# A change to a kernel

A Trainium2 kernel in raw Bass for eight cores. Each change is traced through the code before it is run; then its result is given, and at the end why.

## The inputs

From the reference program:

~~~python
D_MODEL = 1024
BATCH = 8
SEQ = 2048
DEPTH = 2
DEC_BATCH = 128
DEC_SEQ = 8
PAST_LEN = 16384
D_MIX = D_MODEL
D_A = D_MIX // 2
A_HEADS = 8
A_HEAD_DIM = D_A // A_HEADS
CHUNK = 128
D_B = D_MIX // 4
CONV_B = 31
D_C = D_MIX - D_A - D_B
CONV_C = 3
D_IN = 2 * D_A + 2 * D_B + 3 * D_C
D_FF = 4 * D_MODEL
EPS = 1e-6
def setup_inputs(seed: int = 0) -> dict:
    key = jax.random.key(seed)
    ks = jax.random.split(key, 24)
    nrm = lambda k, shp, sc: jax.random.normal(k, shp, jnp.float32) * sc
    return {
        "x_prompt": nrm(ks[0], (BATCH, SEQ, D_MODEL), 1.0),
        "x_sample": nrm(ks[1], (DEC_BATCH, DEC_SEQ, D_MODEL), 1.0),
        "state_conv_b": nrm(ks[2], (DEPTH, DEC_BATCH, CONV_B - 1, D_B), 0.5),
        "state_conv_c": nrm(ks[3], (DEPTH, DEC_BATCH, CONV_C - 1, D_C), 0.5),
        "norm1_g": 1.0 + nrm(ks[4], (DEPTH, D_MODEL), 0.02),
        "w_in": nrm(ks[5], (DEPTH, D_MODEL, D_IN), D_MODEL ** -0.5),
        "a_ln_g": 1.0 + nrm(ks[6], (DEPTH, D_A), 0.02),
        "a_ln_b": nrm(ks[7], (DEPTH, D_A), 0.02),
        "a_ws": nrm(ks[8], (DEPTH, A_HEADS, CHUNK, CHUNK), CHUNK ** -0.5),
        "a_bias": 1.0 + nrm(ks[9], (DEPTH, A_HEADS, CHUNK), 0.02),
        "b_conv_w": nrm(ks[10], (DEPTH, CONV_B, D_B), CONV_B ** -0.5),
        "b_conv_b": nrm(ks[11], (DEPTH, D_B), 0.02),
        "b_ln_g": 1.0 + nrm(ks[12], (DEPTH, D_B), 0.02),
        "b_ln_b": nrm(ks[13], (DEPTH, D_B), 0.02),
        "c_conv_w": nrm(ks[14], (DEPTH, CONV_C, D_C), CONV_C ** -0.5),
        "w_out": nrm(ks[15], (DEPTH, D_MIX, D_MODEL), D_MIX ** -0.5),
        "norm2_g": 1.0 + nrm(ks[16], (DEPTH, D_MODEL), 0.02),
        "w_ff1": nrm(ks[17], (DEPTH, D_MODEL, D_FF), D_MODEL ** -0.5),
        "w_ff2": nrm(ks[18], (DEPTH, D_FF, D_MODEL), D_FF ** -0.5),
        "norm_f_g": 1.0 + nrm(ks[19], (D_MODEL,), 0.02),
    }
~~~

## The kernel

This version passes the check below. Parts that the changes do not touch are left out, as marked.

~~~python
import numpy as np
from contextlib import ExitStack
import concourse.bass as bass
import concourse.mybir as mybir
from concourse.bass_utils import run_bass_kernel_spmd
F32 = mybir.dt.float32
BF16 = mybir.dt.bfloat16
AF = mybir.ActivationFunctionType
ALU = mybir.AluOpType
D = 1024
DA = 512
DB = 256
# ... lines 13 to 15 left out
L = 2
TP = 2048
TS = 128
T = TP + TS
# ... lines 20 to 22 left out
NM = 18
PIECES = [(0, 0, 2), (0, 2, 4), (0, 6, 6), (0, 12, 5), (1, 0, 6), (1, 6, 6), (1, 12, 5)]
NK = len(PIECES)
FLY = [p[0] for p in PIECES]
FT0 = [p[1] for p in PIECES]
NTF = [p[2] for p in PIECES]
NBLK = 4
# ... lines 30 to 34 left out
def ly(m):
    return m // 9
def isamp(m):
    return m % 9 == 8
def nt(m):
    return 1 if isamp(m) else 2
def TI(m):
    return 17 * (m // 9) + 2 * (m % 9)
def tile0(m):
    return 2 * (m % 9)
def halos(m):
    return m + 1 - m // 9
def qn1(m):
    return 0 if m == 0 else 2 * m - 1
def qn2(m):
    return 2 * m + 2 if m < NM - 1 else 2 * NM - 1
NSEQ = [nt(0)] + [n for m in range(NM) for n in ([nt(m + 1)] if m + 1 < NM else []) + [nt(m)]]
def NC(q):
    return sum(NSEQ[:q])
def groups1(k):
    n = NTF[k]
    return [(0, n)] if n <= 2 else [(0, (n + 1) // 2), ((n + 1) // 2, n // 2)]
# ... lines 57 to 77 left out
    return sum(1 for i in range(k + 1) if t < NTF[i])
# ... lines 79 to 92 left out
    return sum(NTF[i] for i in range(k) if FLY[i] == L - 1) + t
# ... lines 94 to 106 left out
        units = stage_units(k)
# ... lines 108 to 116 left out
def units_at(m, pos):
    return PLACE.get(m * len(POS) + POS.index(pos), [])
class Sems:
    pass
def build_nc():
    nc = bass.Bass("TRN2", target_bir_lowering=False)
    def din(name, shape):
        return nc.dram_tensor(name, list(shape), F32, kind="ExternalInput").ap()
    def dout(name, shape):
        return nc.dram_tensor(name, list(shape), F32, kind="ExternalOutput").ap()
# ... lines 127 to 135 left out
    b_conv_w = din("b_conv_w", [L, 31, DB])
    b_conv_b = din("b_conv_b", [L, DB])
    b_ln_g = din("b_ln_g", [L, DB])
    b_ln_b = din("b_ln_b", [L, DB])
    c_conv_w = din("c_conv_w", [L, 3, DC])
    w_out = din("w_out", [L, D, D])
    norm2_g = din("norm2_g", [L, D])
    w_ff1 = din("w_ff1", [L, D, DFF])
    w_ff2 = din("w_ff2", [L, DFF, D])
    norm_f_g = din("norm_f_g", [D])
    y_o = dout("y", [T, D])
    ncbp_o = dout("ncb_p", [L, 30, DB])
    nccp_o = dout("ncc_p", [L, 2, DC])
    ncbs_o = dout("ncb_s", [L, NQ * 30, DB])
    nccs_o = dout("ncc_s", [L, NQ * 2, DC])
# ... lines 151 to 157 stand in the diff
    with ExitStack() as es:
        def sb(name, shape, dt):
            return es.enter_context(nc.sbuf_tensor(name, list(shape), dt))
        def sem(name):
            return es.enter_context(nc.semaphore(name))
        Win = sb("Win", [128, 8, DIN], BF16)
        Wout = sb("Wout", [128, 8, D], BF16)
        W = [sb("W%d" % i, [128, 8, 512], BF16) for i in range(4)]
        XF = sb("XF", [128, 6, D], F32)
        h2T = sb("h2T", [128, 6, 8, 128], BF16)
        aT = sb("aT", [128, 8, 768], BF16)
        XM = [sb("XM%d" % i, [128, 2, D], F32) for i in range(2)]
# ... lines 170 to 176 stand in the diff
        CX = sb("CX", [128, 2, 258], F32)
        acc = sb("acc", [128, 2, 256], F32)
        tcp = sb("tcp", [128, 512], F32)
        th = sb("th", [128, 512], F32)
        wsT = sb("wsT", [128, 8, 128], BF16)
        BD = sb("BD", [128, 8, 128], BF16)
        BB = sb("BB", [128, 4, 128], F32)
        ident = sb("ident", [128, 128], F32)
        cA = sb("cA", [128, 128], F32)
        cB = sb("cB", [128, 36], F32)
        GS = sb("GS", [128, 2, NQ, 38], F32)
# ... lines 188 to 194 stand in the diff
        nst = sb("nst", [128, 2, 3, 2], F32)
        vst = sb("vst", [128, 2, 10], F32)
        yst = sb("yst", [128, 2, 10], F32)
        fst = sb("fst", [128, 2, 3], F32)
        ps = [es.enter_context(nc.psum_tensor("ps%d" % i, [128, 512], F32)) for i in range(8)]
        rl = [rlt[:, i * 384:(i + 1) * 384] for i in range(3)]
# ... lines 201 to 210 stand in the diff
        wsT1 = XF[:, 2, 0:512].bitcast(BF16).rearrange("p (h s) -> p h s", h=8)
        BD1 = XF[:, 2, 512:1024].bitcast(BF16).rearrange("p (h s) -> p h s", h=8)
# ... lines 213 to 241 left out
        S = Sems()
        S.cst = sem("cst")
        S.wm = [sem("wm0"), sem("wm1")]
        S.bias = [sem("bias0"), sem("bias1")]
        S.win = [sem("win%d" % i) for i in range(7)]
        S.wout = sem("wout")
        S.w = [sem("w%d" % i) for i in range(4)]
        S.xml = [sem("xml0"), sem("xml1")]
        S.lnl = sem("lnl")
        S.hst = sem("hst")
        S.gfl = sem("gfl")
        S.h2l = [sem("h2l0"), sem("h2l1")]
        S.gb = [sem("gb0"), sem("gb1")]
        S.xfl = [sem("xfl%d" % i) for i in range(6)]
        S.setl = sem("setl")
        S.xms = [sem("xms0"), sem("xms1")]
        S.hds = sem("hds")
        S.xfs = [sem("xfs%d" % i) for i in range(6)]
        S.spill = sem("spill")
        S.sto = sem("sto")
        S.stp = sem("stp")
        S.ovs = sem("ovs")
        S.consts = sem("consts")
        S.selm = sem("selm")
        S.tril = sem("tril")
        S.p_cst = sem("p_cst")
        S.d_cst = sem("d_cst")
        S.p_ws = sem("p_ws")
        S.a_ws = sem("a_ws")
        S.p_sel = sem("p_sel")
        S.a_sel = sem("a_sel")
        S.p_bd = sem("p_bd")
        S.d_bd = sem("d_bd")
        S.p_rs = sem("p_rs")
        S.d_bb = sem("d_bb")
        S.p_hl = sem("p_hl")
        S.a_hl = sem("a_hl")
        S.a_sq = sem("a_sq")
# ... lines 280 to 287 stand in the diff
        S.p_a = sem("p_a")
        S.p_v = sem("p_v")
        S.p_u = sem("p_u")
        S.p_b = sem("p_b")
        S.p_sp = sem("p_sp")
        S.a_tcp = sem("a_tcp")
        S.a_th = sem("a_th")
        S.a_gv = sem("a_gv")
        S.a_u = sem("a_u")
        S.d_cxh = sem("d_cxh")
        S.d_cx = sem("d_cx")
        S.d_gh = sem("d_gh")
        S.d_g = sem("d_g")
        S.d_cc = sem("d_cc")
        S.d_yc = sem("d_yc")
        S.d_vs = sem("d_vs")
        S.o_vr = sem("o_vr")
        S.d_vn = sem("d_vn")
        S.d_vo = sem("d_vo")
        S.d_mix = sem("d_mix")
        S.d_ya = sem("d_ya")
        S.d_tap = sem("d_tap")
        S.p_ct = sem("p_ct")
        S.d_ys = sem("d_ys")
        S.o_yr = sem("o_yr")
        S.d_yt = sem("d_yt")
        S.p_yb = sem("p_yb")
        S.a_yb = sem("a_yb")
        S.p_wo = sem("p_wo")
        S.d_wo = sem("d_wo")
        S.a_sc = sem("a_sc")
        S.p_st = sem("p_st")
        S.a_st = sem("a_st")
        S.p_sp8 = sem("p_sp8")
        S.a_sp8 = sem("a_sp8")
        S.p_f1 = sem("p_f1")
        S.a_rl = sem("a_rl")
        S.a_f = sem("a_f")
        S.p_f2 = sem("p_f2")
        S.d_x = sem("d_x")
        S.a_zs = sem("a_zs")
        S.o_ze = sem("o_ze")
        S.o_zr = sem("o_zr")
        S.d_y = sem("d_y")
        NHL = 5
        NSS = 5
# ... lines 334 to 338 left out
        def sync_engine(sp):
            def load_x(m):
                s = m % 2
                if m >= 2:
                    sp.wait_ge(S.xms[s], 16 * (m // 2))
                    sp.wait_ge(S.d_xn, NC(qn2(m - 2) + 1))
                if m == 10:
                    sp.wait_ge(S.d_vo, 3)
                t0, n = tile0(m), nt(m)
# ... lines 348 to 356 left out
                if isamp(m):
                    sp.dma_start(out=XM[s][:, 1, 0:512], in_=a_ln_g[ly(m):ly(m) + 1, :].partition_broadcast(128)).then_inc(S.lnl, 16)
                    sp.dma_start(out=XM[s][:, 1, 512:1024], in_=a_ln_b[ly(m):ly(m) + 1, :].partition_broadcast(128)).then_inc(S.lnl, 16)
            def load_hist(m):
# ... lines 361 to 363 left out
                l = ly(m)
# ... lines 365 to 370 left out
            def store_x(m):
                s, t0, n = m % 2, tile0(m), nt(m)
                sp.wait_ge(S.d_wo, 2 * TI(m + 1))
# ... lines 374 to 390 stand in the diff
            def load_xf(k):
                if k == 0:
# ... lines 393 to 395 left out
                for t in range(NTF[k]):
                    if k > 0 and slotuse(t, k - 1) > 0:
                        sp.wait_ge(S.xfs[t], 16 * slotuse(t, k - 1))
                    r = (FT0[k] + t) * 128
                    sp.dma_start(out=XF[:, t, :], in_=xm[FLY[k]][r:r + 128, :]).then_inc(S.xfl[t], 16)
            def store_tile(k, t):
                r = (FT0[k] + t) * 128
                if FLY[k] < L - 1:
# ... lines 404 to 408 left out
            def units(us):
                for (k, b, kind, i) in us:
                    if kind == 1 and b == NBLK - 1 and i == n1u(k) - 1 and k + 1 < NK and len(groups1(k + 1)) > 1:
                        load_h2(k + 1, 0)
                    if kind == 2 and b == NBLK - 1 and i >= NTF[k]:
                        store_tile(k, i - NTF[k])
                        if i == 2 * NTF[k] - 1 and k + 1 < NK:
                            load_xf(k + 1)
# ... lines 417 to 423 left out
            def reload():
                sp.wait_ge(S.spill, 16 * 3)
                sp.wait_ge(S.p_sp, 2 * 9)
                sp.wait_ge(S.d_ya, 2 * 9)
# ... lines 428 to 435 left out
            def store_states(l):
                n = NSS * l
                for s4 in range(4):
                    sp.wait_ge(S.a_st, n + s4 + 1)
                    sp.dma_start(out=ncbs_o[l, s4 * 120:(s4 + 1) * 120, :], in_=so[0:120, s4, :]).then_inc(S.sto, 16)
                sp.wait_ge(S.a_st, n + 5)
# ... lines 442 to 451 left out
            for l in range(L):
                sp.dma_start(out=Wm[l][:, :, :], in_=a_ws[l].rearrange("h t s -> t h s")).then_inc(S.wm[l], 16)
                for hh in range(8):
# ... lines 455 to 460 stand in the diff
            load_gb(0, 1)
            def second_norm(m):
                store_h(m)
                k = ending(m)
                if k is not None:
                    if k == 0 or len(groups1(k)) == 1:
                        load_h2(k, 0)
                    if len(groups1(k)) > 1:
                        load_h2(k, 1)
            for m in range(NM):
                load_hist(m)
                if m == 8:
                    sp.wait_ge(S.d_xn, NC(qn1(8) + 1))
                    load_gb(1, 0)
                if m == 10:
                    sp.wait_ge(S.d_xn, NC(qn2(8) + 1))
# ... lines 477 to 483 left out
                for pos in ("N2", "A5", "A6", "A7", "A8"):
                    units(units_at(m, pos))
# ... lines 486 to 492 stand in the diff
                    sp.dma_start(out=gfb[:], in_=norm_f_g.unsqueeze(0).partition_broadcast(128)).then_inc(S.gfl, 16)
                if m == 8:
                    reload()
                if isamp(m):
                    store_prompt_states(ly(m))
                for pos in ("K", "C1", "C2"):
                    units(units_at(m, pos))
# ... lines 500 to 502 left out
                if isamp(m):
                    store_states(ly(m))
                units(units_at(m, "D"))
# ... lines 506 to 512 left out
            sp.wait_ge(S.sto, 16 * NSS * L)
            sp.wait_ge(S.stp, 16 * 2 * L)
            sp.wait_ge(S.ovs, 16 * L)
        def tensor_engine(pe):
            def proj(m, b, j, off):
                n = 128 * nt(m)
                col = WCOL[j][0] + off
                ins = None
                for k in range(8):
                    ins = pe.matmul(ps[b][:, (off // 128) % 2 * n:((off // 128) % 2 + 1) * n], lhsT=Win[:, k, col:col + 128],
                                    rhs=hT[:, k, :n], start=(k == 0), stop=(k == 7))
# ... lines 524 to 530 stand in the diff
                proj(m, 5, 0, 128).then_inc(S.p_g, 1)
            def a2(m):
                pe.wait_ge(S.win[1], 32 * (ly(m) + 1))
                if m > 0:
                    pe.wait_ge(S.d_ya, 2 * m)
                proj(m, 6, 1, 0)
                proj(m, 6, 1, 128).then_inc(S.p_a, 1)
            def a3(m):
                pe.wait_ge(S.win[2], 32 * (ly(m) + 1))
                if m > 0:
                    pe.wait_ge(S.d_wo, 2 * TI(m))
                proj(m, 4, 2, 0)
                proj(m, 4, 2, 128).then_inc(S.p_c, 1)
            def a4(m):
                pe.wait_ge(S.win[3], 32 * (ly(m) + 1))
# ... lines 546 to 548 left out
            def av(m, tt):
                if tt == 0:
                    pe.wait_ge(S.win[4], 32 * (ly(m) + 1))
# ... lines 552 to 554 left out
                for k in range(8):
                    ins = pe.matmul(ps[4 + tt][:], lhsT=hT[:, k, tt * 128:(tt + 1) * 128], rhs=Win[:, k, 512:1024], start=(k == 0),
                                    stop=(k == 7))
                ins.then_inc(S.p_v, 1)
# ... lines 559 to 568 stand in the diff
                pe.wait_ge(S.win[6], 32 * (ly(m) + 1))
                pe.wait_ge(S.a_gv, TI(m) + 1)
                proj(m, 4, 6, 0)
                proj(m, 4, 6, 128).then_inc(S.p_b, 1)
            def spatial(m):
                pe.wait_ge(S.d_vn, TI(m + 1))
# ... lines 575 to 580 left out
                R = BD if isamp(m) else wsT
                for i in range(2):
                    if i == 0:
                        pe.wait_ge(S.a_gv, TI(m + 1))
                        pe.wait_ge(S.d_cx, m + 1)
                    else:
                        pe.wait_ge(S.a_u, 2 * m + 1)
                    for blk in (2 * i, 2 * i + 1):
                        for tt in range(nt(m)):
                            o = (blk % 2) * 256 + tt * 128
                            for h2 in range(2):
                                h = 2 * blk + h2
# ... lines 593 to 632 stand in the diff
                ins.then_inc(S.p_sp8, 1)
                pe.wait_ge(S.a_sp8, 2 * l + 1)
                for c in range(2):
                    ins = pe.transpose(ps[4][0:2, c * 128:(c + 1) * 128], CX[:, c, 256:258], ident[:])
# ... lines 637 to 646 stand in the diff
                    ins.then_inc(S.p_ct, 1)
# ... lines 648 to 653 stand in the diff
                    pe.wait_ge(S.a_sp8, 2 * (ly(m) + 1))
                for c in range(2):
                    for tt in range(nt(m)):
                        ins = pe.transpose(ps[4][:, c * n + tt * 128:c * n + (tt + 1) * 128], yt[:, tt, c * 128:(c + 1) * 128], ident[:])
                    ins.then_inc(S.p_yb, 1)
            def wo(m):
                pe.wait_ge(S.wout, 64 * (ly(m) + 1))
                pe.wait_ge(S.d_yc, m + 1)
                pe.wait_ge(S.d_ya, 2 * (m + 1))
                pe.wait_ge(S.a_yb, 2 * (m + 1))
                for tt in range(nt(m)):
                    for half in range(2):
                        if tt == 0 and half == 1 and m + 1 < NM:
                            pe.wait_ge(S.a_th, m + 2)
                        if tt == 1 and half == 0 and m + 1 < NM:
                            pe.wait_ge(S.d_g, m + 2)
# ... lines 670 to 673 left out
            def states(m):
                n = NSS * ly(m)
                pe.wait_ge(S.a_sc, 4 * (ly(m) + 1))
                pe.wait_ge(S.d_yt, TI(m + 1))
                if m + 1 < NM:
                    pe.wait_ge(S.d_g, m + 2)
                for s4 in range(4):
                    if s4 >= 2:
                        pe.wait_ge(S.a_st, n + s4 - 1)
                    for c in range(2):
                        ins = pe.transpose(ps[6 + s4 % 2][0:120, c * 128:(c + 1) * 128], [tcp, th][c][:, s4 * 120:(s4 + 1) * 120], ident[:])
                    ins.then_inc(S.p_st, 1)
                pe.wait_ge(S.a_st, n + 3)
                for c in range(2):
                    ins = pe.transpose(ps[6][0:32, c * 128:(c + 1) * 128], [tcp, th][c][:, 480:512], ident[:])
                ins.then_inc(S.p_st, 1)
            def setup(l):
# ... lines 691 to 695 left out
                for hg in range(2):
                    for j in range(4):
                        ins = pe.transpose(ps[2 + hg][:, j * 128:(j + 1) * 128], Wm[l][:, hg * 4 + j, :], ident[:])
# ... lines 699 to 705 stand in the diff
                                        stop=True)
                    ins.then_inc(S.p_sel, 1)
# ... lines 708 to 719 left out
            def f1(k, b, i):
                u = b1(k) + b * n1u(k) + i
                uh, j, hc = unit1(k, b, i)
                t0, n_t = groups1(k)[j]
# ... lines 724 to 730 stand in the diff
                    pe.wait_ge(S.a_sel, 4)
                    pe.wait_ge(S.d_bb, 8)
                n = 128 * n_t
                for c in range(8):
                    ins = pe.matmul(ps[u % 2][:, 0:n], lhsT=W[uh][:, c, hc % 4 * 128:(hc % 4 + 1) * 128], rhs=h2T[:, t0:t0 + n_t, c, :],
# ... lines 736 to 751 left out
            def units(us):
                for (k, b, kind, i) in us:
                    if kind == 1:
# ... lines 755 to 766 stand in the diff
                if m == 0:
                    setup(0)
                a3(m)
                units(units_at(m, "A3"))
                a4(m)
# ... lines 772 to 779 stand in the diff
                if nt(m) == 2:
                    av(m, 1)
# ... lines 782 to 785 left out
                units(units_at(m, "A8"))
                a9(m)
# ... lines 788 to 795 stand in the diff
                units(units_at(m, "A1"))
                if m + 1 < NM:
                    a2(m + 1)
                units(units_at(m, "A2"))
                hist(m)
                if isamp(m):
# ... lines 802 to 808 left out
                if isamp(m):
                    states(m)
# ... lines 811 to 823 stand in the diff
                ins.then_inc(S.a_sq, 1)
# ... lines 825 to 849 stand in the diff
                if m > 0:
                    act.wait_ge(S.d_yc, m)
                act.activation(out=th[:, :n], in_=ps[5][:, :n], func=AF.Tanh, scale=0.5).then_inc(S.a_th, 1)
            def a3(m):
                n = 256 * nt(m)
# ... lines 855 to 858 left out
                if m == 9:
                    act.wait_ge(S.p_st, NSS)
                act.activation(out=tcp[:, :n], in_=ps[4][:, :n], func=AF.Copy).then_inc(S.a_tcp, 1)
            def av(m, tt):
                act.wait_ge(S.p_v, TI(m) + tt + 1)
                if m > 0:
                    act.wait_ge(S.d_vn, TI(m))
                if m == 9:
                    act.wait_ge(S.ovs, 16)
                act.activation(out=gv[:, tt, :], in_=ps[4 + tt][:], func=AF.Gelu_apprx_tanh).then_inc(S.a_gv, 1)
            def au(m, j):
# ... lines 870 to 876 stand in the diff
                i = hl_of(m)
                if i is None:
                    return
                act.wait_ge(S.p_hl, hl_count(m) + 1)
                for c in range(2):
                    if i < 4:
                        act.activation(out=GS[:, c, i * 4:(i + 1) * 4, 0:30],
                                       in_=ps[4][:, c * 128:c * 128 + 120].rearrange("p (q t) -> p q t", q=4), func=AF.Copy,
                                       scale=2.0).then_inc(S.a_hl, 1)
                    else:
                        act.activation(out=CXS[:, c, :, 0:2], in_=q3(ps[4][:, c * 128:c * 128 + 32]), func=AF.Copy).then_inc(S.a_hl, 1)
            def c2(m):
                n = 128 * nt(m)
                if m > 0:
                    act.wait_ge(S.p_wo, 2 * TI(m))
                if m == 9:
                    act.wait_ge(S.sto, 16 * NSS)
                act.wait_ge(S.p_yb, 2 * m + 2)
                for c in range(2):
                    act.activation(out=cat[:, 4 + c, :n], in_=ps[4][:, c * n:(c + 1) * n], func=AF.Silu, scale=blg(ly(m), c),
# ... lines 897 to 903 stand in the diff
                act.activation(out=xnf[0:2, 256:512], in_=ps[4][0:2, 0:256], func=AF.Copy).then_inc(S.a_sp8, 1)
            def states(m):
                n = NSS * ly(m)
                act.wait_ge(S.p_yb, 2 * (m + 1))
                act.wait_ge(S.d_g, min(m + 2, NM))
                act.wait_ge(S.d_cx, m + 1)
                act.wait_ge(S.p_wo, 2 * TI(m + 1))
                for c in range(2):
                    act.activation(out=q3([tcp, th][c][:, 0:480]), in_=GS[:, c, :, 8:38], func=AF.Copy).then_inc(S.a_sc, 1)
                    act.activation(out=q3([tcp, th][c][:, 480:512]), in_=CXS[:, c, :, 8:10], func=AF.Copy).then_inc(S.a_sc, 1)
                for s4 in range(4):
                    act.wait_ge(S.p_st, n + s4 + 1)
                    act.activation(out=so[0:120, s4, :], in_=ps[6 + s4 % 2][0:120, 0:256], func=AF.Copy, scale=0.5
                                   ).then_inc(S.a_st, 1)
                act.wait_ge(S.p_st, n + 5)
                act.activation(out=hst[0:32, :], in_=ps[6][0:32, 0:256], func=AF.Copy).then_inc(S.a_st, 1)
            def setup(l):
                for hg in range(2):
                    act.wait_ge(S.p_ws, 2 * l + hg + 1)
                    act.activation(out=WSL[l][:, hg * 4:(hg + 1) * 4, :], in_=ps[2 + hg][:].rearrange("p (c t) -> p c t", c=4),
                                   func=AF.Copy).then_inc(S.a_ws, 1)
                for hg in range(2):
# ... lines 926 to 928 left out
                    act.activation(out=tmx[hg], in_=ps[hg][0:8, :], func=AF.Copy).then_inc(S.a_sel, 1)
# ... lines 930 to 942 left out
            def square(k, b, i):
                u = b1(k) + b * n1u(k) + i
                uh, j, hc = unit1(k, b, i)
                t0, n_t = groups1(k)[j]
                if uh == 0 and hc == 0 and k + b > 0:
                    pk, pb = (k, b - 1) if b > 0 else (k - 1, NBLK - 1)
                    act.wait_ge(S.p_f2, b2(pk) + (pb * 2 + 1) * NTF[pk] + min(t0 + n_t, NTF[pk]))
                act.wait_ge(S.a_rl, u + 1)
                act.activation(out=aT[:, hc, t0 * 128:(t0 + n_t) * 128], in_=rl[u % 3][:, :128 * n_t], func=AF.Square).then_inc(S.a_f, 1)
# ... lines 952 to 961 left out
            def units(us):
                for (k, b, kind, i) in us:
                    if kind == 1:
                        f1(k, b, i)
# ... lines 966 to 972 stand in the diff
                    setup(0)
                a3(m)
                units(units_at(m, "A3"))
# ... lines 976 to 983 stand in the diff
                if nt(m) == 2:
                    av(m, 1)
# ... lines 986 to 990 left out
                    n1s(m + 1)
# ... lines 992 to 999 stand in the diff
                units(units_at(m, "A1"))
                units(units_at(m, "A2"))
                hist(m)
                if isamp(m):
# ... lines 1004 to 1008 left out
                if isamp(m):
                    states(m)
                units(units_at(m, "D"))
# ... lines 1012 to 1018 stand in the diff
            taps = [0]
            def tap(m):
                l = ly(m)
                n = 128 * nt(m)
                i = taps[0] - 62 * m
                k, c = i // 2, i % 2
                if isamp(m):
# ... lines 1026 to 1028 left out
                if i == 0:
                    dve.wait_ge(S.d_g, m + 1)
                    if isamp(m):
# ... lines 1032 to 1034 left out
                    if m > 0:
                        dve.wait_ge(S.p_ct, TI(m))
# ... lines 1037 to 1046 left out
            def norm_x(m, q, i):
                dve.wait_ge(S.o_rs, q + 1)
                dve.wait_ge(S.gb[i], 16 * (ly(m) + 1))
                for tt in range(nt(m)):
                    dve.scalar_tensor_tensor(out=xn[:, tt, :], in0=XM[m % 2][:, tt, :], scalar=nst[:, q % 2, 2, tt:tt + 1], in1=gb[i][:],
                                             op0=ALU.mult, op1=ALU.mult).then_inc(S.d_xn, 1)
# ... lines 1053 to 1074 left out
            def glu(m):
# ... lines 1076 to 1080 left out
                else:
                    dve.wait_ge(S.d_g, m)
# ... lines 1083 to 1095 left out
                ins.then_inc(S.d_g, 1)
# ... lines 1097 to 1104 left out
            def convc(m):
# ... lines 1106 to 1112 left out
                dve.wait_ge(S.d_g, m + 1)
                if m == 9:
                    dve.wait_ge(S.p_st, NSS)
                for k in range(3):
                    for c in range(2):
                        i = 6 * m + 2 * k + c
                        if isamp(m):
# ... lines 1120 to 1128 left out
            def vnorm(m):
                for tt in range(nt(m)):
                    v = TI(m) + tt
# ... lines 1132 to 1138 stand in the diff
                    l = ly(m)
                    x = XM[m % 2][:, 1, :]
# ... lines 1141 to 1147 left out
            def yc(m):
                n = 128 * nt(m)
                dve.wait_ge(S.p_b, m + 1)
                dve.wait_ge(S.d_cc, 6 * (m + 1))
                if m > 0:
                    dve.wait_ge(S.p_wo, 2 * TI(m))
                if m == 9:
                    dve.wait_ge(S.sto, 16 * NSS)
                dve.tensor_tensor(out=cat[:, 6:8, :n], in0=ps[4][:, 0:2 * n].rearrange("p (c t) -> p c t", c=2), in1=accC[:, :, :n],
                                  op=ALU.mult).then_inc(S.d_yc, 1)
            def ya(m):
                l = ly(m)
                n = 128 * nt(m)
                dve.wait_ge(S.a_u, 2 * (m + 1))
# ... lines 1162 to 1165 left out
                for i in range(2):
                    p = ps[5 + i]
                    dve.wait_ge(S.p_sp, 2 * m + i + 1)
# ... lines 1169 to 1179 left out
                    dve.tensor_tensor(out=cat[:, 2 * i:2 * i + 2, :n], in0=p[:].rearrange("p (c t) -> p c t", c=2)[:, :, :n],
                                      in1=uT[:, 2 * i:2 * i + 2, :n], op=ALU.mult).then_inc(S.d_ya, 1)
            def ystat(m):
                dve.wait_ge(S.p_ct, TI(m + 1))
                for tt in range(nt(m)):
                    dve.bn_stats(out=yst[:, tt, 0:6], in_=ps[7][:, tt * 256:(tt + 1) * 256]).then_inc(S.d_ys, 1)
                for tt in range(nt(m)):
                    dve.wait_ge(S.d_ys, 2 * TI(m) + m + tt + 1)
                    dve.bn_aggr(out=yst[:, tt, 6:8], in_=yst[:, tt, 0:6]).then_inc(S.d_ys, 1)
                n = nt(m)
                dve.wait_ge(S.d_ys, 2 * TI(m + 1) + m)
                dve.tensor_scalar(out=yst[:, 0:n, 8], in0=yst[:, 0:n, 7], scalar1=EPS, scalar2=None, op0=ALU.add).then_inc(S.d_ys, 1)
            def ynorm(m):
                dve.wait_ge(S.o_yr, m + 1)
                dve.wait_ge(S.d_cx, m + 1)
                for tt in range(nt(m)):
                    dve.tensor_scalar(out=yt[:, tt, :], in0=ps[7][:, tt * 256:(tt + 1) * 256], scalar1=yst[:, tt, 6:7],
                                      scalar2=yst[:, tt, 9:10], op0=ALU.subtract, op1=ALU.mult).then_inc(S.d_yt, 1)
            def wo(m):
                for tt in range(nt(m)):
                    for half in range(2):
# ... lines 1201 to 1203 left out
                        dve.tensor_tensor(out=x, in0=ps[4 + 2 * tt + half][:], in1=x, op=ALU.add).then_inc(S.d_wo, 1)
# ... lines 1205 to 1230 left out
            def units(us, m, fill=4):
                for (k, b, kind, i) in us:
                    if kind == 2:
                        f2(k, b, i)
                        if FLY[k] == L - 1 and b == NBLK - 1:
                            if i > NTF[k]:
                                final(k, i - NTF[k] - 1)
                            if i == 2 * NTF[k] - 1:
                                final(k, NTF[k] - 1)
                    if m is not None:
                        some_taps(m, 3 if kind == 1 else 1)
                if m is not None and not us:
                    some_taps(m, fill)
# ... lines 1244 to 1298 left out
        def gpsimd_engine(pool):
# ... lines 1300 to 1328 left out
            def vpow(m):
                n = nt(m)
                pool.wait_ge(S.d_vs, 3 * TI(m + 1))
                pool.tensor_tensor(out=vst[:, 0:n, 9], in0=vst[:, 0:n, 8], in1=mhalf[:, 0:n], op=ALU.pow).then_inc(S.o_vr, 1)
            def ypow(m):
                n = nt(m)
                pool.wait_ge(S.d_ys, 2 * TI(m + 1) + m + 1)
# ... lines 1336 to 1345 left out
            def units(us):
                for (k, b, kind, i) in us:
                    B = k * NBLK + b
                    if kind == 1 and last_use(k, b, i):
                        pool.wait_ge(S.p_f1, b1(k) + b * n1u(k) + i + 1)
                        load_w(B + 1, unit1(k, b, i)[0])
                    if kind == 2 and i % NTF[k] == NTF[k] - 1:
                        pool.wait_ge(S.p_f2, b2(k) + b * 2 * NTF[k] + i + 1)
                        load_w(B + 1, 2 + i // NTF[k])
                    if kind == 2 and FLY[k] == L - 1 and b == NBLK - 1 and i >= NTF[k]:
                        final(k, i - NTF[k])
# ... lines 1357 to 1361 left out
            pool.memset(ident[:], 0.0).then_inc(S.consts, 1)
            pool.memset(mhalf[:], -0.5).then_inc(S.consts, 1)
            pool.wait_ge(S.consts, 2)
# ... lines 1365 to 1381 stand in the diff
            load_wout(0)
            tril(1)
            for m in range(NM):
                for pos in ("A3", "A4", "N2", "A5", "A6"):
                    units(units_at(m, pos))
# ... lines 1387 to 1389 left out
                if m + 1 < NM:
                    norm(qn1(m + 1), nt(m + 1))
# ... lines 1392 to 1394 left out
                units(units_at(m, "A9"))
                if m == 8:
                    pool.wait_ge(S.p_b, m + 1)
# ... lines 1398 to 1407 left out
                if m == 8:
                    pool.wait_ge(S.p_wo, 2 * TI(m + 1))
# ... lines 1410 to 1455 left out
~~~

## The check

Each version is built for the chip and then run in the instruction-level simulator with its race detector on. The run must end, and the outputs must be finite and agree with the reference within bounds. A version can fail by a data race, a semaphore race, a deadlock, NaN or inf, wrong values, a read of memory that it has not written, or a refusal by the build. The simulator fills memory that was never written with NaN and refuses most reads of bytes that still belong to an earlier tile.

## Change 1, to the kernel above

~~~diff
--- before.py
+++ after.py
@@ -151,7 +151,7 @@
     vs_o = dout("v_s", [L, TS, DA])
     xm = [nc.dram_tensor("xm%d" % i, [T, D], F32).ap() for i in range(L)]
     xf = nc.dram_tensor("xf", [T, D], F32).ap()
-    hd = [nc.dram_tensor("hd%d" % i, [17, 128, D], BF16).ap() for i in range(L)]
+    hd = [nc.dram_tensor("hd%d" % i, [T, D], BF16).ap() for i in range(L)]
     wsd = nc.dram_tensor("wsd", [128, 1024], BF16).ap()
     bdd = nc.dram_tensor("bdd", [128, 1024], BF16).ap()
     bbd = nc.dram_tensor("bbd", [128, 512], F32).ap()
@@ -170,7 +170,8 @@
         xn = sb("xn", [128, 2, D], BF16)
         gb = [sb("gb%d" % i, [128, D], F32) for i in range(2)]
         hT = sb("hT", [128, 8, 256], BF16)
-        uv = sb("uv", [128, 2, D], BF16)
+        uT = sb("uT", [128, 4, 256], BF16)
+        vn = sb("vn", [128, 2, DA], BF16)
         cat = sb("cat", [128, 8, 256], BF16)
         gv = sb("gv", [128, 2, DA], F32)
         G = sb("G", [128, 2, 286], F32)
@@ -188,7 +189,6 @@
         CXS = sb("CXS", [128, 2, NQ, 10], F32)
         gfb = sb("gfb", [128, D], F32)
         rlt = sb("rlt", [128, 3 * 384], BF16)
-        ident_bf = sb("ident_bf", [128, 128], BF16)
         hst = sb("hst", [128, 256], F32)
         ones_bf = sb("ones_bf", [128, 64], BF16)
         mhalf = sb("mhalf", [128, 2], F32)
@@ -201,10 +201,6 @@
         junk = rlt[:, 0:D]
         accC = th[:].rearrange("p (c t) -> p c t", c=2)
         xnf = xn[:].rearrange("p t d -> p (t d)").bitcast(F32)
-        psb = [p[:].bitcast(BF16) for p in ps]
-        uT = uv[:, 0, :].rearrange("p (c t) -> p c t", c=4)
-        vn = uv[:, 1, :].rearrange("p (t c) -> p t c", t=2)
-        h2s = uv[:].rearrange("p t (c n) -> p t c n", c=8)
         yt = tcp[:].rearrange("p (t c) -> p t c", t=2)
         so = cat[:].rearrange("p a b -> p (a b)").bitcast(F32).rearrange("p (s c) -> p s c", s=4)
         Wm = [XF[:, i, :].rearrange("p (h s) -> p h s", h=8) for i in range(2)]
@@ -280,8 +276,7 @@
         S.o_ne = sem("o_ne")
         S.o_rs = sem("o_rs")
         S.d_xn = sem("d_xn")
-        S.p_nt = sem("p_nt")
-        S.a_nv = sem("a_nv")
+        S.htl = sem("htl")
         S.p_c = sem("p_c")
         S.p_g = sem("p_g")
         S.p_x = sem("p_x")
@@ -374,17 +369,24 @@
                 sp.dma_start(out=xm[ly(m)][t0 * 128:(t0 + n) * 128, :].rearrange("(t p) d -> p t d", p=128), in_=XM[s][:, 0:n, :]
                              ).then_inc(S.xms[s], 16)
             def store_h(m):
-                t0, n = tile0(m), nt(m)
-                sp.wait_ge(S.a_nv, NC(qn2(m) + 1))
-                sp.dma_start(out=hd[ly(m)][t0:t0 + n].rearrange("t p f -> p t f"),
-                             in_=h2s[:, 0:n, :, :].rearrange("p t c n -> p t (c n)")).then_inc(S.hds, 16)
+                t0, n, q = tile0(m), nt(m), qn2(m)
+                sp.wait_ge(S.d_xn, NC(q + 1))
+                sp.dma_start(out=hd[ly(m)][t0 * 128:(t0 + n) * 128, :].rearrange("(t p) d -> p t d", p=128), in_=xn[:, 0:n, :]
+                             ).then_inc(S.hds, 16)
             def load_h2(k, j):
                 t0, n = groups1(k)[j]
                 if k > 0:
                     sp.wait_ge(S.p_f1, b1(k))
                 sp.wait_ge(S.hds, 16 * (group_of(FLY[k], FT0[k] + t0 + n - 1) + 1))
-                sp.dma_start(out=h2T[:, t0:t0 + n, :, :].rearrange("p t c n -> p t (c n)"),
-                             in_=hd[FLY[k]][FT0[k] + t0:FT0[k] + t0 + n].rearrange("t p f -> p t f")).then_inc(S.h2l[j], 16)
+                for t in range(t0, t0 + n):
+                    r = (FT0[k] + t) * 128
+                    sp.dma_start_transpose(out=h2T[:, t, :, :], in_=hd[FLY[k]][r:r + 128, :]).then_inc(S.h2l[j], 16)
+            def transpose_n1(m):
+                if m > 0:
+                    sp.wait_ge(S.p_b, m)
+                for tt in range(nt(m)):
+                    sp.wait_ge(S.d_xn, NC(qn1(m)) + tt + 1)
+                    sp.dma_start_transpose(out=hT[:, :, tt * 128:(tt + 1) * 128], in_=xn[:, tt, :]).then_inc(S.htl, 16)
             def load_gb(l, i):
                 src = [norm1_g, norm2_g][i]
                 sp.dma_start(out=gb[i][:], in_=src[l:l + 1, :].partition_broadcast(128)).then_inc(S.gb[i], 16)
@@ -455,6 +457,7 @@
                     blk, h2 = hh // 2, hh % 2
                     sp.dma_start(out=BBL[l][h2 * 64:(h2 + 1) * 64, blk, :],
                                  in_=a_bias[l, hh:hh + 1, :].partition_broadcast(64)).then_inc(S.bias[l], 16)
+            transpose_n1(0)
             sp.wait_ge(S.win[3], 32)
             load_x(1)
             sp.wait_ge(S.win[6], 32)
@@ -486,7 +489,10 @@
                 if isamp(m):
                     sp.wait_ge(S.d_vo, 3 * (ly(m) + 1))
                     sp.dma_start(out=vs_o[ly(m), :, :], in_=gv[:, 1, :]).then_inc(S.ovs, 16)
-                for pos in ("A9", "B", "N1", "A1", "A2"):
+                units(units_at(m, "A9"))
+                if m + 1 < NM:
+                    transpose_n1(m + 1)
+                for pos in ("B", "N1", "A1", "A2"):
                     units(units_at(m, pos))
                 if m == 0:
                     spill()
@@ -524,7 +530,7 @@
                 return ins
             def a1(m):
                 pe.wait_ge(S.win[0], 32 * (ly(m) + 1))
-                pe.wait_ge(S.a_nv, NC(qn1(m) + 1))
+                pe.wait_ge(S.htl, 16 * TI(m + 1))
                 if m > 0:
                     pe.wait_ge(S.d_ya, 2 * m - 1)
                 proj(m, 5, 0, 0)
@@ -559,10 +565,12 @@
             def au(m, j):
                 if j == 0:
                     pe.wait_ge(S.win[5], 32 * (ly(m) + 1))
+                    pe.wait_ge(S.d_g, m + 1)
                 if m > 0:
-                    pe.wait_ge(S.a_nv, NC(qn2(m - 1) + 1))
-                else:
-                    pe.wait_ge(S.d_g, 1)
+                    pe.wait_ge(S.d_wo, 2 * TI(m))
+                    pe.wait_ge(S.d_yt, TI(m))
+                    if isamp(m - 1):
+                        pe.wait_ge(S.a_st, NSS * (ly(m - 1) + 1))
                 proj(m, 6 + j, 5, j * 256)
                 proj(m, 6 + j, 5, j * 256 + 128).then_inc(S.p_u, 1)
             def a9(m):
@@ -593,40 +601,19 @@
                                 ins = pe.matmul(ps[5 + i][h2 * 64:(h2 + 1) * 64, o:o + 128],
                                                 lhsT=vn[:, tt, h * 64:(h + 1) * 64], rhs=R[:, h, :], start=True, stop=True)
                     ins.then_inc(S.p_sp, 1)
-            def norm_t(q, banks):
-                for tt in range(NSEQ[q]):
-                    pe.wait_ge(S.d_xn, NC(q) + tt + 1)
-                    for c in range(8):
-                        ins = pe.transpose(psb[banks[tt]][:, c * 128:(c + 1) * 128], xn[:, tt, c * 128:(c + 1) * 128], ident_bf[:])
-                    ins.then_inc(S.p_nt, 1)
-            def n1(m):
-                if m > 0:
-                    pe.wait_ge(S.a_u, 2 * m)
-                    pe.wait_ge(S.d_yc, m)
-                norm_t(qn1(m), NB1)
-            def n2(m):
-                pe.wait_ge(S.d_wo, 2 * TI(m + 1))
-                pe.wait_ge(S.d_yt, TI(m + 1))
-                if m + 1 < NM:
-                    pe.wait_ge(S.d_g, m + 2)
-                if isamp(m):
-                    pe.wait_ge(S.a_st, NSS * (ly(m) + 1))
-                norm_t(qn2(m), NB2)
             def hist(m):
                 i = hl_of(m)
                 if i is None:
                     return
                 n = hl_count(m)
                 pe.wait_ge(S.hst, 16 * (n + 1))
-                pe.wait_ge(S.a_nv, NC(qn1(m + 1) + 1))
+                pe.wait_ge(S.d_yc, m + 1)
                 r = 120 if i < 4 else 32
                 for c in range(2):
                     ins = pe.transpose(ps[4][:, c * 128:c * 128 + r], hst[0:r, c * 128:(c + 1) * 128], ident[0:r, 0:r])
                 ins.then_inc(S.p_hl, 1)
             def prompt_states(m):
                 l = ly(m)
-                if m + 1 < NM:
-                    pe.wait_ge(S.a_nv, NC(qn1(m + 1) + 1))
                 pe.wait_ge(S.d_yc, m + 1)
                 for c in range(2):
                     ins = pe.transpose(ps[4][0:30, c * 128:(c + 1) * 128], G[:, c, 256:286], ident[:])
@@ -637,10 +624,7 @@
                 ins.then_inc(S.p_sp8, 1)
             def c1(m):
                 pe.wait_ge(S.d_tap, 62 * (m + 1))
-                if m + 1 < NM:
-                    pe.wait_ge(S.a_nv, NC(qn1(m + 1) + 1))
-                else:
-                    pe.wait_ge(S.a_u, 2 * NM)
+                pe.wait_ge(S.a_u, 2 * (m + 1))
                 for tt in range(nt(m)):
                     for c in range(2):
                         ins = pe.transpose(ps[7][:, tt * 256 + c * 128:tt * 256 + (c + 1) * 128], acc[:, c, tt * 128:(tt + 1) * 128], ident[:])
@@ -648,6 +632,7 @@
             def c2(m):
                 n = 128 * nt(m)
                 pe.wait_ge(S.d_yt, TI(m + 1))
+                pe.wait_ge(S.d_yc, m + 1)
                 if hl_of(m) is not None:
                     pe.wait_ge(S.a_hl, 2 * (hl_count(m) + 1))
                 if isamp(m):
@@ -699,7 +684,7 @@
                     ins.then_inc(S.p_ws, 1)
                 pe.wait_ge(S.selm, 1)
                 pe.wait_ge(S.d_cst, 3)
-                pe.wait_ge(S.consts, 6)
+                pe.wait_ge(S.consts, 5)
                 for hg in range(2):
                     for j in range(4):
                         ins = pe.matmul(ps[hg][0:8, j * 128:(j + 1) * 128], lhsT=Wm[l][0:8, hg * 4 + j, 0:8], rhs=Sel, start=True,
@@ -724,7 +709,7 @@
                 if first_use(k, b, i):
                     pe.wait_ge(S.w[uh], 32 * (k * NBLK + b + 1))
                 if b == 0 and uh == 0 and hc == 0:
-                    pe.wait_ge(S.h2l[j], 16 * sum(1 for x in range(k + 1) if len(groups1(x)) > j))
+                    pe.wait_ge(S.h2l[j], 16 * sum(groups1(x)[j][1] for x in range(k + 1) if len(groups1(x)) > j))
                 if u >= 2:
                     pe.wait_ge(S.a_rl, u - 1)
                 else:
@@ -755,12 +740,10 @@
                         f1(k, b, i)
                     else:
                         f2(k, b, i)
-            NB1, NB2 = [7, 4], [6, 7]
-            pe.wait_ge(S.consts, 4)
+            pe.wait_ge(S.consts, 3)
             pe.wait_ge(S.cst, 16 * 7)
             pe.transpose(ps[0][:, 0:128], cstA, ident[:]).then_inc(S.p_cst, 1)
             pe.transpose(ps[1][:, 0:NCST], cstB[0:NCST, :], ident[0:NCST, 0:NCST]).then_inc(S.p_cst, 1)
-            n1(0)
             a1(0)
             a2(0)
             for m in range(NM):
@@ -772,8 +755,6 @@
                 if m == 0:
                     setup(1)
                 units(units_at(m, "A4"))
-                if m > 0:
-                    n2(m - 1)
                 units(units_at(m, "N2"))
                 av(m, 0)
                 units(units_at(m, "A5"))
@@ -788,8 +769,6 @@
                 units(units_at(m, "A9"))
                 spatial(m)
                 units(units_at(m, "B"))
-                if m + 1 < NM:
-                    n1(m + 1)
                 units(units_at(m, "N1"))
                 if m + 1 < NM:
                     a1(m + 1)
@@ -811,13 +790,19 @@
                 units(units_at(m, "D"))
             units(units_at(NM, "A3"))
             units(units_at(NM, "A4"))
-            n2(NM - 1)
             units(units_at(NM, "N2"))
             units(stage_units(NK - 1))
         def scalar_engine(act):
             def norm_sq(m, q):
-                if q > 0:
-                    act.wait_ge(S.p_nt, NC(q))
+                if q == qn1(m):
+                    if m >= 2:
+                        act.wait_ge(S.hds, 16 * (m - 1))
+                    elif m == 1:
+                        act.wait_ge(S.htl, 16 * TI(1))
+                elif m + 1 < NM:
+                    act.wait_ge(S.htl, 16 * TI(m + 2))
+                else:
+                    act.wait_ge(S.hds, 16 * m)
                 for tt in range(nt(m)):
                     ins = act.activation(out=xn[:, tt, :], in_=XM[m % 2][:, tt, :], func=AF.Square, scale=1.0 / 32.0,
                                          accum_out=nst[:, q % 2, 0, tt:tt + 1])
@@ -825,25 +810,11 @@
             def n1s(m):
                 act.wait_ge(S.xml[m % 2], 16 * (m // 2 + 1))
                 norm_sq(m, qn1(m))
-            def n1v(m):
-                if m > 0:
-                    act.wait_ge(S.p_b, m)
-                for tt in range(nt(m)):
-                    act.wait_ge(S.p_nt, NC(qn1(m)) + tt + 1)
-                    act.activation(out=hT[:, :, tt * 128:(tt + 1) * 128], in_=psb[[7, 4][tt]].rearrange("p (c n) -> p c n", c=8),
-                                   func=AF.Copy).then_inc(S.a_nv, 1)
             def n2s(m):
                 act.wait_ge(S.d_wo, 2 * TI(m + 1))
                 if isamp(m):
                     act.wait_ge(S.stp, 32 * (ly(m) + 1))
                 norm_sq(m, qn2(m))
-            def n2v(m):
-                act.wait_ge(S.p_sp, 2 * (m + 1))
-                act.wait_ge(S.d_ya, 2 * (m + 1))
-                for tt in range(nt(m)):
-                    act.wait_ge(S.p_nt, NC(qn2(m)) + tt + 1)
-                    act.activation(out=h2s[:, tt, :, :], in_=psb[6 + tt].rearrange("p (c n) -> p c n", c=8), func=AF.Copy
-                                   ).then_inc(S.a_nv, 1)
             def a2(m):
                 n = 256 * nt(m)
                 act.wait_ge(S.p_g, m + 1)
@@ -870,7 +841,7 @@
                 n = 128 * nt(m)
                 act.wait_ge(S.p_u, 2 * m + j + 1)
                 if m > 0:
-                    act.wait_ge(S.hds, 16 * m)
+                    act.wait_ge(S.d_ya, 2 * m)
                 act.activation(out=uT[:, 2 * j:2 * j + 2, :n], in_=ps[6 + j][:, 0:2 * n].rearrange("p (c t) -> p c t", c=2),
                                func=AF.Gelu_apprx_tanh).then_inc(S.a_u, 1)
             def hist(m):
@@ -897,7 +868,8 @@
                                    bias=blb(ly(m), c)).then_inc(S.a_yb, 1)
             def prompt_states(m):
                 l = ly(m)
-                act.wait_ge(S.p_nt, NC(qn1(min(m + 1, NM - 1)) + 1))
+                act.wait_ge(S.htl, 16 * TI(min(m + 2, NM)))
+                act.wait_ge(S.hds, 16 * m)
                 act.wait_ge(S.p_sp8, 2 * l + 1)
                 act.activation(out=xnf[0:30, 0:256], in_=ps[4][0:30, 0:256], func=AF.Copy, scale=0.5).then_inc(S.a_sp8, 1)
                 act.wait_ge(S.p_sp8, 2 * l + 2)
@@ -966,7 +938,6 @@
                     elif FLY[k] == L - 1 and b == NBLK - 1 and i >= NTF[k]:
                         final_sq(k, i - NTF[k])
             n1s(0)
-            n1v(0)
             a2(0)
             for m in range(NM):
                 if m == 0:
@@ -976,8 +947,6 @@
                 if m == 0:
                     setup(1)
                 units(units_at(m, "A4"))
-                if m > 0:
-                    n2v(m - 1)
                 units(units_at(m, "N2"))
                 av(m, 0)
                 units(units_at(m, "A5"))
@@ -992,8 +961,6 @@
                 units(units_at(m, "A8"))
                 units(units_at(m, "A9"))
                 units(units_at(m, "B"))
-                if m + 1 < NM:
-                    n1v(m + 1)
                 units(units_at(m, "N1"))
                 if m + 1 < NM:
                     a2(m + 1)
@@ -1012,7 +979,6 @@
                 n2s(m)
             units(units_at(NM, "A3"))
             units(units_at(NM, "A4"))
-            n2v(NM - 1)
             units(units_at(NM, "N2"))
             units(stage_units(NK - 1))
         def vector_engine(dve):
@@ -1132,7 +1098,7 @@
                     if tt == 0:
                         dve.wait_ge(S.o_vr, m + 1)
                         if m > 0:
-                            dve.wait_ge(S.hds, 16 * m)
+                            dve.wait_ge(S.p_sp, 2 * m)
                     dve.tensor_scalar(out=vn[:, tt, :], in0=gv[:, tt, :], scalar1=vst[:, tt, 6:7], scalar2=vst[:, tt, 9:10],
                                       op0=ALU.subtract, op1=ALU.mult).then_inc(S.d_vn, 1)
                 if isamp(m):
@@ -1365,17 +1331,15 @@
             pool.affine_select(out=ident[:], in_=ident[:], pattern=[[-1, 128]], compare_op=ALU.not_equal, fill=1.0, base=0,
                                channel_multiplier=1).then_inc(S.consts, 1)
             norm(qn1(0), 2)
-            pool.wait_ge(S.consts, 3)
-            pool.tensor_copy(out=ident_bf[:], in_=ident[:]).then_inc(S.consts, 1)
             load_win(0, (2, 3, 4, 5, 6))
             pool.memset(ones_bf[:], 1.0).then_inc(S.consts, 1)
             pool.memset(Msk, 1.0).then_inc(S.consts, 1)
-            pool.wait_ge(S.consts, 6)
+            pool.wait_ge(S.consts, 5)
             for t in range(NQ):
                 pool.tensor_copy(out=Sel[:, t * 8:(t + 1) * 8], in_=ident[0:8, 0:8])
             pool.affine_select(out=q3(Msk), in_=q3(Msk), pattern=[[-8, NQ], [0, 8]], compare_op=ALU.is_ge, fill=0.0, base=0,
                                channel_multiplier=1).then_inc(S.consts, 1)
-            pool.wait_ge(S.consts, 7)
+            pool.wait_ge(S.consts, 6)
             pool.affine_select(out=q3(Msk), in_=q3(Msk), pattern=[[8, NQ], [0, 8]], compare_op=ALU.is_ge, fill=0.0, base=7,
                                channel_multiplier=-1).then_inc(S.selm, 1)
             tril(0)
~~~

### Trace

1. Hunks in order.
- `hd` becomes `[T, D]` bf16, row layout.
- `uv` splits into `uT` and `vn`; `ident_bf`, `psb` and `h2s` go.
- Semaphores `p_nt` and `a_nv` go; `htl` comes.
- `store_h` stores `xn` itself. `load_h2` issues one `dma_start_transpose` per tile on `h2l[j]`. `transpose_n1` is new, SBUF `xn` to SBUF `hT`.
- SP calls `transpose_n1(0)` in the prologue and `transpose_n1(m + 1)` after A9.
- PE: `a1` waits on `htl`; `au`, `hist`, `prompt_states`, `c1` and `c2` get new waits; `n1`, `n2` and `norm_t` go (banks 4, 6, 7).
- `consts` counts drop by one; the `h2l` target changes.
- ScalarE: `norm_sq`, `au` and `prompt_states` waits change; `n1v` and `n2v` go.
- VectorE: `vnorm` waits on `p_sp`. Pool: the `ident_bf` copy goes.

2. Space and names. `uv` held 2·1024·2 = 4096 bytes per partition; `uT` holds 4·256·2 = 2048 and `vn` 2·512·2 = 2048. `ident_bf` gives back 256. No growth. Whether an unprinted line still names `uv`, `psb` or `a_nv` cannot be seen.

3. Layout and operands. `hT[:, :, tt*128:(tt+1)*128]` is [128, 8, 128] and the source `xn[:, tt, :]` is [128, 1024] bf16. The old code put the transpose of columns c·128.. at `hT[:, c, ...]`; the new form asks for the same blocks if 1024 output rows split as (c, p). The builder's split is not printed. The Trainium skill's DMA page asks for HWDGE, a 2-byte dtype, an SBUF destination, a partition dim that is a multiple of 16 and 32-byte alignment. SP issues it, the offset is 256·tt bytes, 128 partitions: all met. That page also warns of two transposing streams; every printed transpose is on SP, one stream.

4. Is `hT` overwritten early? `transpose_n1(m)` waits `S.p_b` ≥ m. For the call with m=1 this is 1, posted by `a9(0)`, which comes after `av` and `au` on PE; matmuls complete in program order. m=9 waits 9, m=17 waits 17. The readers are done. Before reading, `a1(m)` waits `16 * TI(m + 1)`: m=0 → 32, m=8 → 17·16 = 272, m=17 → 34·16 = 544. These are exact totals of everything issued, since the transposes of m+1 need `p_b`, which follows `a1(m)`. A partial mix of increments cannot meet it.

5. Is `xn` reused early? The norm order is n1(0), n1(1), n2(0), n1(2), n2(1), and so on. n1(1) waits `htl` 32. n2(0) waits 16·TI(2) = 64, after n1(1)'s transposes. n1(2) waits `hds` 16, after store_h(0). n1(9) waits 128, after store_h(7). n2(16) waits `htl` 16·TI(18) = 544. n2(17) follows n2(16) and waits `hds` 272 = 17 stores. VectorE writes `xn` only after `o_rs`, which follows `a_sq`. The chain holds.

6. `xnf` aliases `xn`. `prompt_states(8)` waits `htl` 16·TI(10), so transpose_n1(9) has read `xn`, and n2s(8) later waits `stp` 32. For m=17, TI(18) and `hds` 272 cover store_h(16). Both overlaps are ordered.

7. `hds` and `hd`. Can store g+1 help meet the wait for store g? store_h(1) needs `d_xn` of n2(1), which ScalarE issues behind n1s(2), and that waits `hds` 16. So store g lands before store g+1 is issued. `load_h2` waits on the exact group before reading `hd`; rows reach (12+5)·128 = 2176 = T.

8. `h2l`. `groups1(x)[j][1]` is the tile count: NTF 2, 4, 6, 5 gives j=0 counts 2, 2, 3, 3 and j=1 counts 2, 3, 2 from k=1. For k=2, j=0 the wait is 16·7, equal to what was issued. load_h2(k) first waits `p_f1` ≥ b1(k), so earlier waits and reads of `h2T` are finished.

9. PSUM after the removals.
- Bank 6: `au(m,0)` follows wo(m-1), states(m-1) and a2(m), closed by `d_wo`, `a_st` and `d_g` m+1.
- Bank 7: `au(m,1)` follows wo, c1 and states, closed by `d_wo`, `d_yt` and `a_st`. c1(m) after au(m,1) waits `a_u` 2(m+1).
- Bank 4: `hist(m)` follows a9(m), read by `yc`, closed by `d_yc` m+1. `c2` has the same wait plus `a_hl` and `a_sp8`.
- Bank 5: a1(m+1) still waits `d_ya` 2m+1, wo waits `a_th`.
The printed banks are covered. The bank of `a4` is in left-out lines.

10. `uT`: ScalarE waits `d_ya` 2m, the reads by ya(m-1). `vn`: VectorE waits `p_sp` 2m, the reads by spatial(m-1). No alias with a store remains.

11. `consts`. Pool posts 1, 2, 3 (ident), 4 (ones), 5 (Msk), waits 5, posts 6, waits 6. PE waits 3, then 5. The counts agree; a wait in unprinted code cannot be checked.

12. Deadlock: PE at a1(m+1) now hangs on SP reaching `transpose_n1(m + 1)`. What can hold SP there? `p_b` and `d_xn` depend on earlier PE work only. `load_h2(k+1,0)` in units waits for f1 units that PE has already run at the same position. `load_h2(k,1)` in second_norm waits for all f1 of piece k-1; PE's last stage begins after N2 of NM, which suggests that earlier stages end by then, though the placement lines are left out.

13. A sharper place: VectorE runs `final(k, i - NTF[k] - 1)` one unit late, so a last-layer `store_tile` may wait on the following unit (its wait is left out). If that pair straddled A9 and A1, a cycle would form. It concerns the last six units of pieces 4 and 5. With pieces ending at m=11, 14 and 17, these would sit at the end of a three-step stage of 112 units, at A6 to A8 for piece 4 and at A3 to N2 for piece 5. A straddle looks unlikely. Piece 6 runs when no `transpose_n1` is left.

14. Prologue: `transpose_n1(0)` waits `d_xn` 1 and 2; the old `win[3]` wait there already followed Pool's norm(0). `load_gb(0, 0)` must be in left-out lines before it, as the only printed loads of `gb[0]` serve layer 1.

15. Weighing. No printed line leaves an access unordered. The riskiest new access is the DMA write of `hT`, closed by `sp.wait_ge(S.p_b, m)` before it and `pe.wait_ge(S.htl, 16 * TI(m + 1))` after it. What remains is an SP cycle through left-out waits, or a builder objection to the three-dimensional transpose output. The forecast is a pass.

Verdict before the run: it passes the check (chance of passing: 74 in 100).

### Result

The version passed the check. It also gave the right result on a Trainium2 chip.

## Why change 1 passed

A near version failed with a data race:

~~~text
RaceCondition: Single-core race (core 0)
WRITE(xn) without proper synchronization with prior op READ(xn) that updates hds to 272, but this WRITE only waited on hds >= 256. The prior op is SDMA packets on HWDGE queue of SP (qSPDynamicHW) engines 0,1,2,3,4,5,6,7,8,9,10,11,12,13,14,15 (#224 on engine 0).
Prior Instruction I-19306 :  SP DMACopy out=[dt.bfloat16@hd1_set+1835008:[[1024, 128], [131072, 2], [1, 1024]]] in=[dt.bfloat16@xn_set:[[2048, 128], [1024, 2], [1, 1024]]] queue=qSPDynamicHW mode=Copy oob_is_err=True cce_op=AluOpType.bypass single_packet=False ant_dge_precooked=True  update:S[hds]+=16
[cut]
~~~

From that version to this one:

~~~diff
--- before.py
+++ after.py
@@ -870,4 +870,5 @@
                 l = ly(m)
                 act.wait_ge(S.htl, 16 * TI(min(m + 2, NM)))
+                act.wait_ge(S.hds, 16 * m)
                 act.wait_ge(S.p_sp8, 2 * l + 1)
                 act.activation(out=xnf[0:30, 0:256], in_=ps[4][0:30, 0:256], func=AF.Copy, scale=0.5).then_inc(S.a_sp8, 1)
~~~

The easiest place to break is `xnf`, a float view of `xn`. Before the change only TensorE read a normalised tile out of `xn`; now DMAs do, `store_h` among them. In `prompt_states` ScalarE writes `xnf[0:30, 0:256]`, so the last store out of `xn` must have landed.

At m=8 this is already so: `n1s(9)` waited `hds` 16·8 = 128, and the tile normalised after it leaves by transposes, covered by `htl` 16·TI(10). At m=17 no n1(18) follows. The last user of `xn` before this write is `store_h(16)`, the 17th store, which brings `hds` to 272. `htl` 16·TI(18) = 544 counts only transposes that finished before n2(16).

The near version lacks `act.wait_ge(S.hds, 16 * m)`. Its message names a read that takes `hds` to 272, into `hd1` at 1835008 = 1792·1024, row 14·128: `store_h(16)`. The 256 matches 16·(17−1) from `n1s(17)`. The message does not name the writing instruction. The only line that differs stands before the two `xnf` activations, and the next printed writer, `n2s(17)`, waits `hds` 272 itself, so the write is one of these activations. The rule, from the message and the skill's DMA page, is that, of the counts on a DMA's own semaphore, only the full completion count releases the bytes.

The trace in hindsight. The forecast was right. Step 1 has a slip: TensorE's `prompt_states` gets no new wait; it loses the one on `a_nv` and keeps `d_yc`. Step 12 says too much with "earlier PE work only": `d_xn` of n1(m+1) also hangs on ScalarE's wait for `hds`, or for `htl` at n1(1), which SP's own DMAs post. Neither slip changes the verdict. Step 6 decided it: "For m=17, TI(18) and hds 272 cover store_h(16)". Recounted, 544 covers the transposes and 272 alone covers the store. Step 15 ranked the `hT` write as riskiest; the near run shows the `xnf` write was the sharp one, already closed in step 6.

Steps 12 and 13 rested on left-out placement and wait lines, step 14 on an inferred `load_gb(0, 0)`, step 8 on the unprinted `b1`. The pass settles the open doubts for the checker: the builder's split of the three-dimensional transpose output, leftover names, `consts` counts and the possible SP cycle. The correct chip run separately bears out the transpose layout there.

To carry over. When a buffer's reader moves from an engine to a DMA, list every later write of it through any alias, and check the last trip, where the usual next user is missing, for a wait on that DMA's own full count.
